# A change to a kernel

A Trainium2 kernel in Tile. Each change is traced through the code before it is run; then its result is given, and at the end why.

## The inputs

From the reference program:

~~~python
D_MODEL = 1024
BATCH = 1
SEQ = 512
DEPTH = 1
CHUNK = 64
N_MEM = 256
EPS = 1e-6
NEG_INF = -1e30
N_NORMS = 6
BRANCH_DIM = D_MODEL // 2
N_BRANCH = 3
HEAD_DIM = 64
A_Q_HEADS = BRANCH_DIM // HEAD_DIM
A_KV_HEADS = 2
A_GROUP = A_Q_HEADS // A_KV_HEADS
A_Q_DIM = A_Q_HEADS * HEAD_DIM
A_KV_DIM = A_KV_HEADS * HEAD_DIM
WINDOW = 128
WINDOW_CHUNKS = WINDOW // CHUNK
ATT_BLOCK = 128
SGU_CHUNK = 128
SGU_GROUPS = 4
SGU_DIM = BRANCH_DIM
SGU_GROUP_DIM = SGU_DIM // SGU_GROUPS
POOL_WINDOWS = (2, 4, 8, 16)
POOL_GROUPS = 4
POOL_DIM = BRANCH_DIM
POOL_GROUP_DIM = POOL_DIM // POOL_GROUPS
IN_SIZES = (A_Q_DIM, A_KV_DIM, A_KV_DIM, SGU_DIM, SGU_DIM, POOL_DIM, N_BRANCH * D_MODEL)
IN_DIM = A_Q_DIM + 2 * A_KV_DIM + 2 * SGU_DIM + POOL_DIM + N_BRANCH * D_MODEL
MEM_HEADS = 4
MEM_HEAD_DIM = 128
MEM_DIM = MEM_HEADS * MEM_HEAD_DIM
D_FF = 4 * D_MODEL
kernel_name = "hybrid_gated_parallel_streaming_trunk"
_drawn_inputs = setup_inputs
def setup_inputs(seed: int = 0) -> dict:
    key = jax.random.key(seed)
    ks = jax.random.split(key, 20)
    f32 = jnp.float32
    def dense(k, shape, fan_in):
        return jax.random.normal(k, shape, f32) * (fan_in ** -0.5)
    return {
        "x": jax.random.normal(ks[0], (BATCH, SEQ, D_MODEL), f32),
        "mem": jax.random.normal(ks[1], (BATCH, N_MEM, D_MODEL), f32),
        "g_norm": 1.0 + 0.1 * jax.random.normal(ks[2], (DEPTH, N_NORMS, D_MODEL), f32),
        "g_mem": 1.0 + 0.1 * jax.random.normal(ks[3], (DEPTH, D_MODEL), f32),
        "w_in": dense(ks[4], (DEPTH, D_MODEL, IN_DIM), D_MODEL),
        "attn_sinks": 0.5 * jax.random.normal(ks[5], (DEPTH, A_Q_HEADS), f32),
        "w_spatial": dense(ks[6], (DEPTH, SGU_GROUPS, SGU_CHUNK, SGU_CHUNK), SGU_CHUNK),
        "b_spatial": 1.0 + 0.1 * jax.random.normal(ks[7], (DEPTH, SGU_GROUPS, SGU_CHUNK), f32),
        "g_sgu": 1.0 + 0.1 * jax.random.normal(ks[8], (DEPTH, SGU_DIM), f32),
        "w_pool": dense(ks[9], (DEPTH, POOL_GROUPS, POOL_GROUP_DIM, POOL_GROUP_DIM), POOL_GROUP_DIM),
        "pool_scale": 1.0 + 0.1 * jax.random.normal(ks[10], (DEPTH, POOL_DIM), f32),
        "w_branch": dense(ks[11], (DEPTH, N_BRANCH, BRANCH_DIM, D_MODEL), BRANCH_DIM),
        "w_out": dense(ks[12], (DEPTH, D_MODEL, D_MODEL), D_MODEL),
        "w_q_mem": dense(ks[13], (DEPTH, D_MODEL, MEM_DIM), D_MODEL),
        "w_kv_mem": dense(ks[14], (DEPTH, D_MODEL, 2 * MEM_DIM), D_MODEL),
        "w_o_mem": dense(ks[15], (DEPTH, MEM_DIM, D_MODEL), MEM_DIM),
        "w_up": dense(ks[16], (DEPTH, D_MODEL, D_FF), D_MODEL),
        "w_down": dense(ks[17], (DEPTH, D_FF, D_MODEL), D_FF),
    }
def setup_inputs(seed=0):
    import zlib
    import numpy as np
    out = dict(_drawn_inputs(seed))
    spreads = {}
    factors = {'attn_sinks': 23.983}
    for name, (base, spread) in spreads.items():
        noise = np.random.default_rng([zlib.crc32(name.encode()), seed]).standard_normal(out[name].shape)
        drawn = base * np.exp(spread * noise) if base else spread * noise
        out[name] = __import__('jax').numpy.asarray(drawn.astype(out[name].dtype))
    for name, factor in factors.items():
        out[name] = (out[name] * factor).astype(out[name].dtype)
    return out
~~~

## The kernel

This version passes the check below. Parts that the changes do not touch are left out, as marked.

~~~python
import math
from contextlib import ExitStack
import numpy as np
import concourse.bass as bass
import concourse.tile as tile
from concourse import mybir
from concourse._compat import with_exitstack
F32 = mybir.dt.float32
F32R = mybir.dt.float32r
AF = mybir.ActivationFunctionType
ALU = mybir.AluOpType
AX = mybir.AxisListType
P = 128
D = 1024
S = 512
NT = S // P
KD = D // P
HALF = 256
M = 256
EPS = 1e-6
NEG = -8e30
NSLOT, NHALF, NBIG = 29, 9, 8
NRING, NMORE = 6, 2
WARM = 10
LAG = 2
FILL0 = 2
AHEAD = 4
UPK, UP0 = 4, 5
NPAIR = 4
T_Q = 0
T_K = T_Q + 4
T_V = T_K + 1
T_SV = T_V + 1
T_SU = T_SV + 4
T_PC = T_SU + 4
T_GATE = T_PC + 4
T_BR = T_GATE + 24
T_OUT = T_BR + 12
T_QM = T_OUT + 8
T_KM = T_QM + 4
T_VM = T_KM + 4
T_OM = T_VM + 4
T_UP = T_OM + 4
T_DN = T_UP + 32
START = (T_K, T_V, T_Q)
N_W = T_DN + 32
C_ID, C_MA, C_M0, C_RC = 0, 128, 384, 640
C_N = 672
V_G, V_GM, V_PS = 0, 48, 56
V_N = 60
@with_exitstack
def trunk(ctx: ExitStack, tc: tile.TileContext, xT, xt0, memT, wst, cst, vec, rows, wsp, wpl, out):
    nc = tc.nc
    tn = ctx.enter_context(tc.tile_pool(name="tn", bufs=1))
    per = ctx.enter_context(tc.tile_pool(name="per", bufs=1))
    wp = ctx.enter_context(tc.tile_pool(name="wp", bufs=1))
    sl = ctx.enter_context(tc.tile_pool(name="sl", bufs=1))
    pp = ctx.enter_context(tc.tile_pool(name="pp", bufs=8, space=bass.MemoryType.PSUM))
    cs = per.tile([P, C_N], F32, name="cs")
    vc = per.tile([P, 64], F32, name="vc")[:, :V_N]
    ident = cs[:, C_ID:C_ID + P]
    ones = tn.tile([P, 1], F32, name="ones")
    mhalf = tn.tile([P, 4], F32, name="mhalf")
    def slot(name, dt=F32, shape=None):
        return sl.tile(shape or [P, S], dt, name=name, tag="slot", bufs=NSLOT)
    late = []
    def half(name):
        return late[0].tile([P, HALF], F32, name=name, tag="half", bufs=NHALF)
    def tiny(name, bufs=3):
        return tn.tile([P, 4], F32, name=name, tag=name, bufs=bufs)
    def pair(name, shape=None):
        return slot(name + "h", F32R, shape), slot(name + "l", F32R, shape)
    def pair_of(pool, name):
        return tuple(pool.tile([P, S], F32R, name=name + z, tag="act", bufs=2 * KD) for z in "hl")
    def bank(name="ps"):
        return pp.tile([P, 512], F32, name=name, tag="ps")
    keep = tc.keep_in_program_order
    def mm(*args, **kw):
        keep(nc.tensor.matmul(*args, **kw))
    def turn(o, i):
        keep(nc.tensor.transpose(o, i, ident))
    wdma = {}
    nparts = [0]
    def parts_of(name, shape=None):
        nparts[0] += 1
        pool, n = (late[0], NMORE) if late and nparts[0] % 4 == 0 else (wp, NRING)
        return tuple(pool.tile(shape or [P, 1024], F32R, name=f"w{c}{name}", tag=f"w{c}", bufs=n) for c in ("hi", "lo"))
    def wraw(i):
        return wp.tile([P, 1024], F32, name=f"wraw{i}", tag="wraw", bufs=2)
    def wtiles(i):
        return wraw(i), *parts_of(i)
    def wtile(i, fence=()):
        raw, hi, lo = wtiles(i)
        wdma[i] = nc.sync.dma_start(raw, wst[i]).ins
        with ExitStack() as c:
            for ins in fence:
                c.enter_context(tc.issue_after(ins))
            split(hi, lo, raw)
        return hi, lo
    def after(i, dst, src):
        with tc.issue_after(wdma[i]):
            nc.sync.dma_start(dst, src)
    def free(ins):
        return ins
    def split(hi, lo, src, order=free):
        return (order(nc.scalar.copy(hi, src)).ins,
                order(nc.vector.tensor_tensor(lo, src, hi.bitcast(F32), op=ALU.subtract)).ins)
    def split_scaled(hi, lo, src, g, order=free):
        order(nc.scalar.activation(hi, src, AF.Identity, scale=g))
        order(nc.vector.scalar_tensor_tensor(lo, src, g, hi.bitcast(F32), op0=ALU.mult, op1=ALU.subtract))
    def mm3(o, a, b, first, last):
        mm(o, lhsT=a[0], rhs=b[0], start=first, stop=False)
        mm(o, lhsT=a[0], rhs=b[1], start=False, stop=False)
        mm(o, lhsT=a[1], rhs=b[0], start=False, stop=last)
    def blk(w, j, n=P):
        return tuple(z[:, j * n:(j + 1) * n] for z in w)
    def cut(act, lo, hi):
        return tuple(z[:, lo:hi] for z in act)
    def halfcut(hf):
        return hf * HALF, (hf + 1) * HALF
    def gemm(w, act, j0, nk, ps, lo=0, hi=S):
        for k in range(nk):
            mm3(ps, blk(w, j0 + k), cut(act[k], lo, hi), k == 0, k == nk - 1)
    def sqacc(sacc, src, first, n, eng=None, order=free):
        if first:
            order(nc.scalar.activation(sacc, src, AF.Square))
        else:
            sq = half("sq") if n == HALF else slot("sq")
            order(nc.scalar.activation(sq, src, AF.Square))
            order((eng or nc.vector).tensor_tensor(sacc, sacc, sq, op=ALU.add))
    class Rstd:
        def __init__(self, sacc, n, dim=D):
            self.t = n // P
            ps = bank()
            for i in range(self.t):
                mm(ps[:, i:i + 1], lhsT=sacc[:, i * P:(i + 1) * P], rhs=ones, start=True, stop=True)
            ms, self.rs = tiny("ms"), tiny("rs", 4)
            nc.vector.tensor_scalar(ms[:, :self.t], ps[:, :self.t], 1.0 / dim, EPS, op0=ALU.mult, op1=ALU.add)
            nc.gpsimd.tensor_tensor(self.rs[:, :self.t], ms[:, :self.t], mhalf[:, :self.t], op=ALU.pow)
        def spread(self):
            ps = bank()
            for i in range(self.t):
                mm(ps[:, i * P:(i + 1) * P], lhsT=self.rs[:, i:i + 1].broadcast_to([P, P]), rhs=ident,
                   start=True, stop=True)
            return ps[:, :self.t * P]
        def copied(self):
            n = self.t * P
            t = half("rb") if n == HALF else slot("rb")
            self.end = nc.vector.tensor_copy(t, self.spread()).ins
            return t
    with ExitStack() as c1:
        a = c1.enter_context(tc.tile_pool(name="a", bufs=1))
        def whole(name, dt=F32, shape=None):
            return a.tile(shape or [P, 4, HALF], dt, name=name, tag="s", bufs=8)
        rows2 = [a.tile([P, 2, S], F32, name=f"xr{i}", tag="wq", bufs=4) for i in range(4)]
        prob = {0: whole("s0")}
        warm, ps = slot("warm"), bank()
# ... lines 158 to 160 left out
        for _ in range(WARM):
# ... lines 162 to 164 left out
        sink = tn.tile([P, 8], F32, name="sink")
        raw = {i: wtiles(START[i]) for i in range(3)}
        order = [("x", 0), ("w", 0, 0, 256), ("w", 1, 0, 256), ("x", 1), ("x", 2), ("w", 0, 256, 512), ("w", 1, 256, 512),
                 ("x", 3), ("w", 0, 512, 1024), ("w", 1, 512, 1024), ("x", 4), ("x", 5), ("x", 6), ("x", 7)]
# ... lines 169 to 190 left out
        def block(i, w=None, fence=()):
            ps = bank()
            gemm(w or wtile(i, fence), xg, 0, KD, ps)
            return ps
        def scaled(ps, name):
            t = slot(name)
            nc.vector.tensor_tensor(t, ps, rb0, op=ALU.mult)
            return t
# ... lines 199 to 207 left out
        def slot1(name, dt=F32, shape=None):
            return a.tile(shape or [P, S], dt, name=name, tag="slot1", bufs=4)
# ... lines 210 to 218 left out
        def quad(name, dt=F32R):
            return a.tile([P, 4, S], dt, name=name, tag="y", bufs=4)
        yah, yal = quad("yah"), quad("yal")
        nsink = tn.tile([P, 8], F32, name="nsink")
# ... lines 223 to 227 left out
        def products(n):
            ks = max(n - 1, 0) * P
            ps = {(h, bp): bank() for bp in range(2) for h in range(2)}
            for b in range(4):
                for x, y, z in ((0, 0, 0), (0, 1, 1), (1, 0, 2)):
                    for h in range(2):
                        r = slice(h * 64, (h + 1) * 64)
                        mm(ps[h, b // 2][:, b % 2 * 256:(b % 2 + 1) * 256], lhsT=q[b][x][r, n * P:(n + 1) * P],
                           rhs=kk[y][r, ks:ks + 256], start=z == 0, stop=z == 2)
            for h in range(2):
                raws[2 * n + h] = [ps[h, bp] for bp in range(2)]
# ... lines 239 to 257 left out
        def normalised(i):
            es, den, rd = stats[i]
            nc.vector.tensor_tensor(den, den, es, op=ALU.add)
            nc.vector.reciprocal(rd, den)
            for b in range(4):
                z = prob[i][:, b, :]
                nc.scalar.activation(z, z, AF.Identity, scale=rd[:, b:b + 1])
        def turned(i):
            n, h = units[i]
            ptr[i] = tuple(whole(f"t{i}{z}", F32R, [P, 2, S]) for z in "hl")
            for kb in range(2 if n else 1):
                pt = bank()
                for b in range(4):
                    turn(pt[:, b * P:(b + 1) * P], prob[i][:, b, kb * P:(kb + 1) * P])
                ends[i] = split(*(z[:, kb, :] for z in ptr[i]), pt)
        def mixed(i):
            n, h = units[i]
            r = slice(h * 64, (h + 1) * 64)
            ks = max(n - 1, 0)
            po = bank()
            nb = 2 if n else 1
            for kb in range(nb):
                mm3(po, (vh[:, ks + kb, :], vl[:, ks + kb, :]), tuple(z[:, kb, :] for z in ptr[i]), kb == 0, kb == nb - 1)
            po4 = po[r].rearrange("p (b i) -> p b i", b=4)
            split(yah[r, :, n * P:(n + 1) * P], yal[r, :, n * P:(n + 1) * P], po4)
        def fence(j):
            i = j - FILL0 - AHEAD
            if i >= 0:
                return exps[min(i, len(exps) - 1)], maxed[min(i, len(exps) - 1)]
            return qend if j > 1 else (r0.end,)
        ssv = tn.tile([P, NT], F32, name="ssv")
        vn, wsv = [], []
        def vgate(t):
            if not wsv:
                wsv.extend(wtile(T_SV + i, fence(8 + i)) for i in range(4))
            ps = bank()
            for k in range(KD):
                mm3(ps, cut(xg[k], t * P, (t + 1) * P), blk(wsv[k // 2], k % 2, 512), k == 0, k == KD - 1)
            vn.append(ps)
        def vgelu(t):
            gv = slot1(f"gv{t}")
            nc.scalar.activation(gv, vn[t], AF.Gelu_apprx_tanh, scale=r0.rs[:, t:t + 1])
            nc.scalar.activation(slot("sq"), gv, AF.Square, accum_out=ssv[:, t:t + 1])
            vn[t] = gv
        c, u = quad("c", F32), quad("u", F32)
        def into(z, g, i, j):
            nc.vector.tensor_tensor(z[:, g, :], block(i, None, fence(j)), rb0, op=ALU.mult)
# ... lines 305 to 358 left out
        nc.gpsimd.tensor_tensor(rsv, msv, mhalf, op=ALU.pow)
        def sub(o, p, q):
            nc.vector.tensor_tensor(o, p, q, op=ALU.subtract)
        def add(o, p, q):
            nc.vector.tensor_tensor(o, p, q, op=ALU.add)
        def mul(o, p, q):
            nc.vector.tensor_tensor(o, p, q, op=ALU.mult)
        def each(y):
            return [tuple(z[:, b, :] for z in y) for b in range(4)]
        ys = {0: each((yah, yal))}
        ncr = tn.tile([P, NT], F32, name="nrs")
        nc.vector.tensor_scalar_mul(ncr, r0.rs, -1.0)
        xs = {i: tuple(whole(f"x{i}{z}", F32R) for z in "hl") for i in (5, 7, 6, 3)}
        def quarters(j):
# ... lines 373 to 377 left out
            a0, a1, b0, b1 = lo[:, :, :HALF], lo[:, :, HALF:], hi[:, :, :HALF], hi[:, :, HALF:]
            def cast(i, src, sign=None):
                h, l = (z[:, 2 * j:2 * j + 2, :] for z in xs[i])
                if sign:
                    split_scaled(h, l, src, sign)
                else:
                    split(h, l, src)
# ... lines 385 to 391 left out
            cast(3, b0)
        def block_of(i, j, tb):
            t = slice(tb * P, (tb + 1) * P)
            if i in xs:
                return tuple(z[:, j, t] for z in xs[i])
            hf, k = {1: (0, j), 2: (0, 4 + j), 4: (1, 4 + j)}[i]
            return tuple(z[:, hf * HALF + tb * P:hf * HALF + (tb + 1) * P] for z in xg[k])
        wq, sg, acc, pss = {}, {}, {}, {}
        def quarter(n, ab, of="wq"):
            got = []
            for pp in range(2):
                t = (a.tile([P, 1024], F32, name=f"wq{ab}", tag="wq", bufs=4) if of == "wq" else wraw(f"q{ab}"))
                nc.sync.dma_start(t, wst[T_GATE + 8 * n + 2 * ab + pp])
                got.append(t)
            return got
        def gathered(n):
            wq[0], wq[1] = quarter(n, 0), quarter(n, 1)
        def plus(q, n, ab):
            for pp in range(2):
                nc.gpsimd.dma_start(q[pp], wst[T_GATE + 8 * n + 2 * ab + pp], accum_op=ALU.add)
# ... lines 412 to 441 left out
        GROUP = {1: "y", 6: "y", 7: "y", 4: "y", 5: "z", 3: "z", 2: "x"}
        AT = {1: (0, 0), 2: (0, 0), 6: (0, 1), 3: (0, 1), 7: (1, 1), 4: (1, 0)}
        def gproduct(n, i, ws):
            for tb in range(2):
                g = GROUP[i]
# ... lines 447 to 469 left out
                if i in (2, 3, 4, 7):
                    nc.scalar.activation(z, ps if i == 4 else z, AF.Sigmoid, scale=(ncr if cc else r0.rs)[:, t:t + 1])
                    if n == 0:
                        mul(acc[t, cc], acc[t, cc], z)
        def bunit(n, cc, t, ws):
            ps = bank()
            for b in range(4):
                mm3(ps, cut(ys[n][b], t * P, (t + 1) * P), cut(ws[b // 2], b % 2 * 512, b % 2 * 512 + 512), b == 0, b == 3)
            if n == 0:
                acc[t, cc] = slot(f"acc{t}{cc}")
                nc.scalar.copy(acc[t, cc], ps)
            else:
                z = sg[t, cc]
                mul(z, z, ps)
                add(acc[t, cc], acc[t, cc], z)
        def bready(n, cc):
            return [wtile(T_BR + 4 * n + 2 * cc + p) for p in range(2)]
        def spatial():
            yb = quad("ybh"), quad("ybl")
            ys[1] = each(yb)
            for g in range(4):
                ps = bank()
                for n in range(NT):
                    mm(ps[:, n * P:(n + 1) * P], lhsT=vn[n][:, g * P:(g + 1) * P], rhs=wsT[:, g, :], start=True, stop=True)
                t = slot(f"sp{g}")
                nc.vector.tensor_tensor(t.rearrange("p (n i) -> p n i", n=NT), ps.rearrange("p (n i) -> p n i", n=NT),
                                        bsp[:, g:g + 1, :].broadcast_to([P, NT, P]), op=ALU.add)
                mul(t, t, u[:, g, :])
                split(*ys[1][g], t)
        def pooled():
            ps = [bank() for _ in range(4)]
            for g in range(4):
                mm(ps[g], lhsT=wpool[:, g, :], rhs=c[:, g, :], start=True, stop=True)
            yc = quad("ych"), quad("ycl")
            ys[2] = each(yc)
            for g in range(4):
                split_scaled(*ys[2][g], ps[g], vc[:, V_PS + g:V_PS + g + 1])
        mg = []
        def merged(hf):
            if not mg:
                mg.extend(pair(f"mg{k}") for k in range(KD))
# ... lines 511 to 523 left out
        G = [1, 5, 2, 6, 7, 4, 3]
        steps = [("B", 0, 0), ("B", 0, 1), ("S",), ("P",)] + [("G", 0, i) for i in G] + [("G", 1, i) for i in G] + [
            ("B", 1, 0), ("B", 1, 1)] + [("G", 2, i) for i in G] + [("E", 0), ("E", 1)]
        got = {}
        def prepare(st):
            if st == ("B", 0, 1):
                quarters(0)
                for t in range(NT):
                    nc.vector.scalar_tensor_tensor(vn[t], vn[t], rsv[:, t:t + 1], gsg, op0=ALU.mult, op1=ALU.mult)
            if st == ("S",):
                quarters(1)
                gathered(0)
            if st[0] == "B":
                return bready(*st[1:])
            if st[0] == "G":
                return gready(*st[1:])
            if st[0] == "E":
                return bready(2, st[1])
# ... lines 542 to 562 left out
    late.append(ctx.enter_context(tc.tile_pool(name="late", bufs=1)))
    x, xend = {}, {}
    def gvec(i, k):
        return vc[:, V_G + i * KD + k:V_G + i * KD + k + 1]
    def rstd(ss, name):
        ms, rs = tiny("ms")[:, 0:1], tiny(name, NT)[:, 0:1]
        nc.vector.scalar_tensor_tensor(ms, ss[:, 0:1], EPS, ss[:, 1:2], op0=ALU.add, op1=ALU.add)
        nc.gpsimd.tensor_tensor(rs, ms, mhalf[:, 0:1], op=ALU.pow)
        return rs
    def squares(ss, c, src):
        nc.scalar.activation(slot("sq"), src, AF.Square, scale=1.0 / 32, accum_out=ss[:, c:c + 1])
    def residual(t, ss, yg):
        rs = rstd(ss, "ry")
        for c in range(2):
            xend[t] = nc.vector.scalar_tensor_tensor(x[t][c], yg[c], rs, x[t][c], op0=ALU.mult, op1=ALU.add).ins
    def factor(t):
        ss = tiny("sx")
        for c in range(2):
            squares(ss, c, x[t][c])
        return rstd(ss, "rx")
    def by_channel(hf, dst, gi):
        for k in range(0, KD, 2):
            pt = bank()
# ... lines 586 to 596 left out
    with ExitStack() as c2:
        m = c2.enter_context(tc.tile_pool(name="m", bufs=1))
        def big(name, dt=F32, shape=None):
            return m.tile(shape or [P, 4, HALF], dt, name=name, tag="big", bufs=NBIG)
# ... lines 601 to 604 left out
        def fetched(k):
            mt[k] = half(f"mt{k}")
            nc.gpsimd.dma_start(mt[k], memT[k * P:(k + 1) * P, :])
        def memory(k):
            if k + 4 < KD:
                fetched(k + 4)
            split_scaled(*mx[k], mt[k], vc[:, V_GM + k:V_GM + k + 1])
            sqacc(ssm, mt[k], k == 0, M, nc.gpsimd)
        for k in range(4):
            fetched(k)
        def grow(name, at):
            g = big(name, F32, [P, 1024])
            nc.gpsimd.dma_start(g, rows[0:1, at:at + 1024].broadcast_to([P, 1024]))
            return g
# ... lines 619 to 621 left out
        def projected(c, t):
            ps = bank()
            for k in range(KD):
                mm3(ps, cut(mg[k], t * P, (t + 1) * P), blk(wout[c, k // 2], k % 2, 512), k == 0, k == KD - 1)
            if c == 0:
                sss[t] = tiny("sy", NT)
            squares(sss[t], c, ps)
            ygs[t, c] = slot("yg") if c else yg0[t // 2][:, t % 2, :]
            mul(ygs[t, c], ps, g1[:, c * 512:(c + 1) * 512])
            if c:
                residual(t, sss[t], (ygs[t, 0], ygs[t, 1]))
# ... lines 633 to 656 left out
        def keys(h):
            ps = bank()
            gemm(wtile(T_KM + h), mx, 0, KD, ps[:, :M], 0, M)
            t = half("kt")
            nc.vector.tensor_tensor(t, ps[:, :M], rbm, op=ALU.mult)
            kend.append(split(*(z[:, h % 2, :] for z in km[h // 2]), t))
# ... lines 663 to 669 left out
        rsc = [tn.tile([P, NT], F32, name=f"rsc{i}") for i in range(2)]
# ... lines 671 to 674 left out
        def act(name, shape=None, dt=F32R):
            return m.tile(shape or [P, S], dt, name=name, tag="act", bufs=2 * KD)
        def queries(*hs):
            w, ps = [wtile(T_QM + h) for h in hs], [bank() for h in hs]
            for k in range(KD):
                for z, p in zip(w, ps):
                    mm3(p, blk(z, k), xm[k], k == 0, k == KD - 1)
            for h, p in zip(hs, ps):
                qm[h] = pair(f"qm{h}")
                qend[h] = split(*qm[h], p)
# ... lines 685 to 700 left out
        def values(t):
            if not wvm:
                wvm.extend(wtile(T_VM + i, ()) for i in range(4))
            ps = bank()
            for k in range(KD):
                mm3(ps, cut(mx[k], t * P, (t + 1) * P), blk(wvm[k // 2], k % 2, 512), k == 0, k == KD - 1)
            vm[t] = pair(f"vm{t}")
            split_scaled(*vm[t], ps, rm.rs[:, t:t + 1])
        def mturned(h):
            for kb in range(2):
                pt = bank()
                for t in range(NT):
                    turn(pt[:, t * P:(t + 1) * P], sx[h][t // 2][:, t % 2, kb * P:(kb + 1) * P])
                ptm[h, kb] = (act(f"p{h}{kb}h"), act(f"p{h}{kb}l")) if h < 2 else pair(f"p{h}{kb}")
                split(*ptm[h, kb], pt)
        def mmixed(h):
            po = bank()
            for kb in range(2):
                mm3(po, cut(vm[kb], h * P, (h + 1) * P), ptm[h, kb], kb == 0, kb == 1)
            om[h] = act(f"om{h}h"), act(f"om{h}l")
            oend[h] = split(*om[h], po)
# ... lines 722 to 765 left out
    with ExitStack() as c3:
        f = c3.enter_context(tc.tile_pool(name="f", bufs=1))
        dr = c3.enter_context(tc.tile_pool(name="dr", bufs=1, space=bass.MemoryType.DRAM))
        rel = {}
        def relu2(ps, i, lo, hi):
            g, a, j = i // 8, i % 8 // 4, i % 4
            if (g, a) not in rel:
                rel[g, a] = f.tile([P, NPAIR, S], F32, name=f"r{g}{a}", tag="r", bufs=2)
            z = rel[g, a][:, j, lo:hi]
            nc.scalar.activation(z, ps[:, :hi - lo], AF.Relu)
            nc.scalar.activation(z, z, AF.Square)
        def whole(name):
            return f.tile([P, 1024], F32, name=name, tag="q", bufs=8)
        qs = {}
        def loads(g, *quarters):
            for ab in quarters:
                for pp in range(2):
                    i = T_DN + 8 * g + 4 * ab[0] + 2 * ab[1] + pp
                    qs[g, ab, pp] = whole(f"q{ab[0]}{ab[1]}")
                    wdma[i] = nc.sync.dma_start(qs[g, ab, pp], wst[i]).ins
                    if ab == (0, 1):
                        nc.gpsimd.dma_start(qs[g, ab, pp], wst[i + 4], accum_op=ALU.add)
        wup = [wtile(T_UP + i, oend[2 + i // 2] if i < 4 else ()) for i in range(UP0)]
        pss = [bank() for _ in range(UPK)]
        for k in range(KD):
            for j in range(UPK):
                mm3(pss[j][:, :HALF], blk(wup[j], k), cut(xf[k], 0, HALF), k == 0, k == KD - 1)
        for i in range(UPK):
            relu2(pss[i], i, 0, HALF)
        by_channel(1, xf, 4)
        for j in range(UPK, UP0):
            ps = bank()
            gemm(wup[j], xf, 0, KD, ps[:, :HALF], 0, HALF)
            relu2(ps, j, 0, HALF)
        loads(0, (0, 0), (0, 1))
        for j in range(UP0):
# ... lines 802 to 804 left out
        xd = dr.tile([S, D], F32, name="xd")
# ... lines 806 to 808 left out
        rq, rq32 = (tn.tile([P, NT], F32, name=z) for z in ("rq", "rq32"))
        for t in range(NT):
            rx = factor(t)
            nc.vector.tensor_tensor(rq[:, t:t + 1], rx, rx, op=ALU.mult)
        nc.vector.tensor_scalar_mul(rq32, rq, 1.0 / 32)
        def up(i, w):
            ps = bank()
            gemm(w, xf, 0, KD, ps)
            relu2(ps, i, 0, S)
        acc, sums = {}, {}
        def sub(o, p, q):
            nc.vector.tensor_tensor(o, p, q, op=ALU.subtract)
        def add(o, p, q):
            nc.vector.tensor_tensor(o, p, q, op=ALU.add)
        def halves(g, a):
            return rel[g, a][:, :, :HALF], rel[g, a][:, :, HALF:]
        def parts(src, name):
            act = parts_of(f"a{name}", [P, NPAIR, HALF])
            split(*act, src)
            return act
        def ready(g, i):
            def q(ab, pp):
                return qs[g, ab, pp]
            def new(name):
                sums[g, name] = f.tile([P, NPAIR, HALF], F32, name=name, tag="s", bufs=2)
                return sums[g, name]
            def plus(ab, of):
                for pp in range(2):
                    nc.gpsimd.dma_start(q(ab, pp), wst[T_DN + 8 * g + 4 * of[0] + 2 * of[1] + pp],
                                        accum_op=ALU.add)
            a0, a1 = halves(g, 0)
            if i == 1:
                first, second = a0, (0, 0)
            if i == 7:
                first, second = new("s3"), (0, 1)
                sub(first, a0, a1)
            if i > 1 and i != 7:
                b0, b1 = halves(g, 1)
            if i == 5:
                first, second = new("s1"), (0, 0)
                sub(first, b1, a1)
            if i == 6:
                first, second = new("s2"), (0, 0)
                add(first, sums[g, "s1"], a0)
            if i == 4:
                first, second = b1, (0, 0)
            if i == 3:
                first, second = sums[g, "s2"], (1, 1)
                sub(first, first, b0)
            if i == 2:
                first, second = b0, (1, 0)
            act, ws = parts(first, i), []
            for pp in range(2):
                w = parts_of(f"b{i}")
                split(*w, q(second, pp))
                ws.append(w)
            if i in (1, 5, 6):
                plus((0, 0), {1: (0, 1), 5: (1, 1), 6: (1, 0)}[i])
            return act, ws
        def product(g, i, act, ws):
            for tb in range(2):
                ps = bank()
                for j in range(NPAIR):
                    mm3(ps, tuple(z[:, j, tb * P:(tb + 1) * P] for z in act), cut(ws[j // 2], j % 2 * 512, j % 2 * 512 + 512),
                        j == 0, j == NPAIR - 1)
                if g == 0:
                    acc[i, tb] = (slot(f"m{i}{tb}") if i not in (1, 7) else
                                  f.tile([P, S], F32, name=f"m{i}{tb}", tag="m", bufs=4))
                    nc.scalar.copy(acc[i, tb], ps)
                else:
                    add(acc[i, tb], acc[i, tb], ps)
        RESULT = {(0, 0): 2, (0, 1): 3, (1, 0): 4, (1, 1): 7}
        def combine():
            for tb in range(2):
                p = {n: acc[n, tb] for n in range(1, 8)}
                add(p[2], p[2], p[1])
                sub(p[6], p[6], p[1])
                sub(p[7], p[6], p[7])
                sub(p[4], p[4], p[7])
                sub(p[7], p[7], p[5])
                sub(p[5], p[6], p[5])
                sub(p[3], p[5], p[3])
        xt, gy = {}, []
        def down(a, act, ws):
            finish = None
            for t in range(NT):
                hf, tb = divmod(t, 2)
                got, last = [], t == NT - 1
                order = keep if a and t >= NT - 2 else free
                for lo, hi in ((0, 512), (512, 896), (896, 1024)) if a and last else ((0, 512), (512, 1024)):
                    n, c = hi - lo, lo // 512
                    ps = bank()[:, :n]
                    for j in range(4):
                        x2 = cut(act[j], t * P, (t + 1) * P) if a else tuple(z[:, j, tb * P:(tb + 1) * P] for z in act[hf])
                        mm3(ps, x2, cut(ws[j], lo, hi), j == 0, j == 3)
                    yv = acc[RESULT[hf, c], tb][:, lo - 512 * c:hi - 512 * c]
                    if a and hi == D:
                        gain(got[0], order)
                    order(nc.vector.tensor_tensor(yv, yv, ps, op=ALU.add))
                    if a:
                        s2 = tiny("s2")[:, 0:1]
                        nc.scalar.activation(slot("sq")[:, :n], yv, AF.Square, scale=rq32[:, t:t + 1], accum_out=s2)
                        got.append((lo, hi, yv, slot("yg")[:, :n], s2))
                        if finish and lo == 0:
                            finish()
                if a:
                    finish = ended(t, got, order)
                    if last:
                        finish()
        def gain(part, order):
            lo, hi, yv, yg, _ = part
            c = lo // 512
            order(nc.vector.tensor_tensor(yg, yv, gy[c][:, lo - 512 * c:hi - 512 * c], op=ALU.mult))
        def ended(t, got, order):
            rs, rr, ms = tiny("rst", 2)[:, 0:1], tiny("rr", 2)[:, 0:1], tiny("m2")[:, 0:1]
            order(nc.vector.scalar_tensor_tensor(ms, got[0][4], EPS, got[1][4], op0=ALU.add, op1=ALU.add))
            gain(got[1], order)
            if len(got) > 2:
                m2, ms = ms, tiny("m2")[:, 0:1]
                order(nc.vector.tensor_tensor(ms, got[2][4], m2, op=ALU.add))
            nc.gpsimd.tensor_tensor(rs, ms, mhalf[:, 0:1], op=ALU.pow)
            if len(got) > 2:
                gain(got[2], order)
            def finish():
                order(nc.vector.tensor_tensor(rr, rs, rq[:, t:t + 1], op=ALU.mult))
                for lo, hi, yv, yg, _ in got:
                    order(nc.vector.scalar_tensor_tensor(yv, yg, rr, xt[t][:, lo:hi], op0=ALU.mult, op1=ALU.add))
                    if hi % 512 == 0:
                        hf, tb = divmod(t, 2)
                        nc.sync.dma_start(out[t * P:(t + 1) * P, hi - 512:hi], acc[RESULT[hf, hi // 512 - 1], tb])
            return finish
        steps = [("U", 5), ("U", 6), ("M", 0, 1), ("U", 7), ("M", 0, 7)]
        for g in range(3):
            u = 8 * g + 8
            if g:
                steps += [("U", u - 4), ("U", u - 3), ("M", g, 1), ("U", u - 2), ("U", u - 1), ("M", g, 7)]
            steps += [("U", u), ("M", g, 5), ("U", u + 1), ("M", g, 6), ("U", u + 2), ("M", g, 4), ("U", u + 3),
                      ("M", g, 3), ("M", g, 2)]
        steps += [("C",)] + [("U", i) for i in range(28, 32)] + [("D", 0), ("D", 1)]
        def prepare(st):
            if st[0] == "U":
                return wtile(T_UP + st[1])
            if st[0] == "D":
                a = st[1]
                if a == 0:
                    gy.extend(slot(f"gy{c}") for c in range(2))
                    for c in range(2):
                        nc.sync.dma_start(gy[c], rows[0:1, 1032 + c * 512:1032 + (c + 1) * 512].broadcast_to([P, 512]))
                if a == 0:
                    act = [tuple(f.tile([P, NPAIR, HALF], F32R, name=f"e{c}", tag="q", bufs=8) for c in "hl")
                           for _ in range(2)]
                    for z, src in zip(act, halves(3, a)):
                        split(*z, src)
                else:
                    act = [pair(f"e{j}") for j in range(4)]
                    for j in range(4):
                        split(*act[j], rel[3, a][:, j, :])
                ws = [wtile(T_DN + 24 + 4 * a + j) for j in range(4)]
                if a == 0:
                    for t in range(NT):
                        xt[t] = whole(f"xt{t}")
                        nc.sync.dma_start(xt[t], xd[t * P:(t + 1) * P, :])
                return act, ws
            if st[0] == "M":
                g, i = st[1:]
                if st[1:] == (0, 1):
                    loads(0, (1, 1), (1, 0))
                got = ready(g, i)
                if i == 4 and g < 2:
                    loads(g + 1, (0, 0), (0, 1))
                if i == 2 and g < 2:
                    loads(g + 1, (1, 1), (1, 0))
                return got
        got = {}
        for n in range(-2, len(steps)):
            if n >= 0 and steps[n] == ("D", 0):
                got[n + 1] = prepare(steps[n + 1])
            if n + 2 < len(steps) and n + 2 != len(steps) - 1:
                got[n + 2] = prepare(steps[n + 2])
            if n < 0:
                continue
            st = steps[n]
            if st[0] == "U":
                up(st[1], got.pop(n))
            elif st[0] == "M":
                product(st[1], st[2], *got.pop(n))
            elif st[0] == "C":
                combine()
            else:
                down(st[1], *got.pop(n))
def _stationary(w, cols):
    k = w.shape[0] // P
    return [np.ascontiguousarray(w[:, c].reshape(k, P, P).transpose(1, 0, 2)).reshape(P, k * P) for c in cols]
def _stream(w_in, w_branch, w_out, w_q_mem, w_kv_mem, w_o_mem, w_up, w_down):
# ... lines 1003 to 1005 left out
    moving = lambda w: [np.ascontiguousarray(w[2 * i * P:2 * (i + 1) * P].reshape(2, P, 512).transpose(1, 0, 2))
                        .reshape(P, 1024) for i in range(4)]
    two = lambda w, k, c: np.concatenate([w[(k + j) * P:(k + j + 1) * P, c * 512:(c + 1) * 512] for j in range(2)], axis=1)
    t = _stationary(w_in, heads + blocks(512, 2))
    t += moving(w_in[:, 1280:1792])
    t += _stationary(w_in, blocks(768, 4))
    t += _stationary(w_in, blocks(1792, 4))
    for n in range(3):
        w = w_in[:, 2304 + n * D:2304 + (n + 1) * D]
        t += [two(w, 4 * a + 2 * p, c) for a in range(2) for c in range(2) for p in range(2)]
    for n in range(3):
        wb = w_branch[n]
        if n == 0:
            wb = wb[np.concatenate(heads)]
        t += [two(wb, 2 * p, c) for c in range(2) for p in range(2)]
    t += [two(w_out, 2 * p, c) for c in range(2) for p in range(4)]
    t += _stationary(w_q_mem, blocks(0, 4))
    t += _stationary(w_kv_mem, blocks(0, 4))
    t += moving(w_kv_mem[:, 512:])
    t += [two(w_o_mem, 2 * p, c) for c in range(2) for p in range(2)]
    t += _stationary(w_up, blocks(0, 32))
    t += [two(w_down, 8 * g + 4 * a + 2 * p, c) for g in range(3) for a in range(2) for c in range(2) for p in range(2)]
    t += [w_down[i * P:(i + 1) * P] for i in range(24, 32)]
    return np.stack(t)
def _constants():
    c = np.zeros((P, C_N), np.float32)
    c[:, C_ID:C_ID + P] = np.eye(P)
    q = np.arange(P)[:, None] // 64
    k = np.arange(256)[None, :] // 64
    c[:, C_MA:C_MA + 256] = np.where((k <= q + 2) & (k >= q), 0.0, NEG)
    c[:, C_M0:C_M0 + 256] = np.where(k <= q, 0.0, NEG)
    c[:, C_RC:C_RC + 16] = 1.0 / (np.arange(16) + 1.0)
    return c
def kernel(**inputs):
# ... lines 1040 to 1058 left out
    args = [nc.dram_tensor(k, a.shape, mybir.dt.from_np(a.dtype), kind="ExternalInput").ap()
            for k, a in arrays.items()]
    args.append(nc.dram_tensor("out", (S, D), F32, kind="ExternalOutput").ap())
# ... lines 1062 to 1066 left out
~~~

## The check

Each version is built for the chip and then run in the instruction-level simulator with its race detector on. The run must end, and the outputs must be finite and agree with the reference within bounds. A version can fail by a data race, a semaphore race, a deadlock, NaN or inf, wrong values, a read of memory that it has not written, or a refusal by the build. The simulator fills memory that was never written with NaN and refuses most reads of bytes that still belong to an earlier tile. Tile gives a tile its slot at its first write; tiles of one tag take their slots in the order in which the code first writes them, while other ready work may be reordered; a deadlock over slots is found when the kernel is built.

## Change 1, to the kernel above

~~~diff
--- before.py
+++ after.py
@@ -26,7 +26,8 @@
 FILL0 = 2
 AHEAD = 4
 UPK, UP0 = 4, 5
-NPAIR = 4
+NPAIR = (2, 4, 4, 4)
+FIRST = (0, 4, 12, 20, 28)
 T_Q = 0
 T_K = T_Q + 4
 T_V = T_K + 1
@@ -768,23 +769,28 @@
         dr = c3.enter_context(tc.tile_pool(name="dr", bufs=1, space=bass.MemoryType.DRAM))
         rel = {}
         def relu2(ps, i, lo, hi):
-            g, a, j = i // 8, i % 8 // 4, i % 4
-            if (g, a) not in rel:
-                rel[g, a] = f.tile([P, NPAIR, S], F32, name=f"r{g}{a}", tag="r", bufs=2)
-            z = rel[g, a][:, j, lo:hi]
+            r, j = divmod(i, 4)
+            if r not in rel:
+                rel[r] = f.tile([P, 4, S], F32, name=f"r{r}", tag="r", bufs=2)
+            z = rel[r][:, j, lo:hi]
             nc.scalar.activation(z, ps[:, :hi - lo], AF.Relu)
             nc.scalar.activation(z, z, AF.Square)
         def whole(name):
             return f.tile([P, 1024], F32, name=name, tag="q", bufs=8)
         qs = {}
+        def tiles_of(g, ab):
+            n = NPAIR[g] // 2
+            at = T_DN + FIRST[g] + (2 * ab[0] + ab[1]) * n
+            return range(at, at + n)
         def loads(g, *quarters):
             for ab in quarters:
-                for pp in range(2):
-                    i = T_DN + 8 * g + 4 * ab[0] + 2 * ab[1] + pp
-                    qs[g, ab, pp] = whole(f"q{ab[0]}{ab[1]}")
-                    wdma[i] = nc.sync.dma_start(qs[g, ab, pp], wst[i]).ins
+                qs[g, ab] = []
+                for pp, i in enumerate(tiles_of(g, ab)):
+                    q = whole(f"q{ab[0]}{ab[1]}")
+                    qs[g, ab].append(q)
+                    wdma[i] = nc.sync.dma_start(q, wst[i]).ins
                     if ab == (0, 1):
-                        nc.gpsimd.dma_start(qs[g, ab, pp], wst[i + 4], accum_op=ALU.add)
+                        nc.gpsimd.dma_start(q, wst[tiles_of(g, (1, 1))[pp]], accum_op=ALU.add)
         wup = [wtile(T_UP + i, oend[2 + i // 2] if i < 4 else ()) for i in range(UP0)]
         pss = [bank() for _ in range(UPK)]
         for k in range(KD):
@@ -821,21 +827,20 @@
         def add(o, p, q):
             nc.vector.tensor_tensor(o, p, q, op=ALU.add)
         def halves(g, a):
-            return rel[g, a][:, :, :HALF], rel[g, a][:, :, HALF:]
-        def parts(src, name):
-            act = parts_of(f"a{name}", [P, NPAIR, HALF])
+            n = NPAIR[g]
+            r, j = divmod(FIRST[g] + a * n, 4)
+            return rel[r][:, j:j + n, :HALF], rel[r][:, j:j + n, HALF:]
+        def parts(g, src, name):
+            act = tuple(z[:, :NPAIR[g], :] for z in parts_of(f"a{name}", [P, 4, HALF]))
             split(*act, src)
             return act
         def ready(g, i):
-            def q(ab, pp):
-                return qs[g, ab, pp]
             def new(name):
-                sums[g, name] = f.tile([P, NPAIR, HALF], F32, name=name, tag="s", bufs=2)
+                sums[g, name] = f.tile([P, 4, HALF], F32, name=name, tag="s", bufs=2)[:, :NPAIR[g], :]
                 return sums[g, name]
             def plus(ab, of):
-                for pp in range(2):
-                    nc.gpsimd.dma_start(q(ab, pp), wst[T_DN + 8 * g + 4 * of[0] + 2 * of[1] + pp],
-                                        accum_op=ALU.add)
+                for q, i in zip(qs[g, ab], tiles_of(g, of)):
+                    nc.gpsimd.dma_start(q, wst[i], accum_op=ALU.add)
             a0, a1 = halves(g, 0)
             if i == 1:
                 first, second = a0, (0, 0)
@@ -848,19 +853,19 @@
                 first, second = new("s1"), (0, 0)
                 sub(first, b1, a1)
             if i == 6:
-                first, second = new("s2"), (0, 0)
-                add(first, sums[g, "s1"], a0)
+                first, second = sums[g, "s1"], (0, 0)
+                add(first, first, a0)
             if i == 4:
                 first, second = b1, (0, 0)
             if i == 3:
-                first, second = sums[g, "s2"], (1, 1)
+                first, second = sums[g, "s1"], (1, 1)
                 sub(first, first, b0)
             if i == 2:
                 first, second = b0, (1, 0)
-            act, ws = parts(first, i), []
-            for pp in range(2):
+            act, ws = parts(g, first, i), []
+            for q in qs[g, second]:
                 w = parts_of(f"b{i}")
-                split(*w, q(second, pp))
+                split(*w, q)
                 ws.append(w)
             if i in (1, 5, 6):
                 plus((0, 0), {1: (0, 1), 5: (1, 1), 6: (1, 0)}[i])
@@ -868,9 +873,9 @@
         def product(g, i, act, ws):
             for tb in range(2):
                 ps = bank()
-                for j in range(NPAIR):
+                for j in range(NPAIR[g]):
                     mm3(ps, tuple(z[:, j, tb * P:(tb + 1) * P] for z in act), cut(ws[j // 2], j % 2 * 512, j % 2 * 512 + 512),
-                        j == 0, j == NPAIR - 1)
+                        j == 0, j == NPAIR[g] - 1)
                 if g == 0:
                     acc[i, tb] = (slot(f"m{i}{tb}") if i not in (1, 7) else
                                   f.tile([P, S], F32, name=f"m{i}{tb}", tag="m", bufs=4))
@@ -889,32 +894,28 @@
                 sub(p[5], p[6], p[5])
                 sub(p[3], p[5], p[3])
         xt, gy = {}, []
-        def down(a, act, ws):
+        def down(act, ws):
             finish = None
             for t in range(NT):
                 hf, tb = divmod(t, 2)
                 got, last = [], t == NT - 1
-                order = keep if a and t >= NT - 2 else free
-                for lo, hi in ((0, 512), (512, 896), (896, 1024)) if a and last else ((0, 512), (512, 1024)):
+                order = keep if t >= NT - 2 else free
+                for lo, hi in ((0, 512), (512, 896), (896, 1024)) if last else ((0, 512), (512, 1024)):
                     n, c = hi - lo, lo // 512
                     ps = bank()[:, :n]
                     for j in range(4):
-                        x2 = cut(act[j], t * P, (t + 1) * P) if a else tuple(z[:, j, tb * P:(tb + 1) * P] for z in act[hf])
-                        mm3(ps, x2, cut(ws[j], lo, hi), j == 0, j == 3)
+                        mm3(ps, cut(act[j], t * P, (t + 1) * P), cut(ws[j], lo, hi), j == 0, j == 3)
                     yv = acc[RESULT[hf, c], tb][:, lo - 512 * c:hi - 512 * c]
-                    if a and hi == D:
+                    if hi == D:
                         gain(got[0], order)
                     order(nc.vector.tensor_tensor(yv, yv, ps, op=ALU.add))
-                    if a:
-                        s2 = tiny("s2")[:, 0:1]
-                        nc.scalar.activation(slot("sq")[:, :n], yv, AF.Square, scale=rq32[:, t:t + 1], accum_out=s2)
-                        got.append((lo, hi, yv, slot("yg")[:, :n], s2))
-                        if finish and lo == 0:
-                            finish()
-                if a:
-                    finish = ended(t, got, order)
-                    if last:
+                    s2 = tiny("s2")[:, 0:1]
+                    nc.scalar.activation(slot("sq")[:, :n], yv, AF.Square, scale=rq32[:, t:t + 1], accum_out=s2)
+                    got.append((lo, hi, yv, slot("yg")[:, :n], s2))
+                    if finish and lo == 0:
                         finish()
+                finish = ended(t, got, order)
+            finish()
         def gain(part, order):
             lo, hi, yv, yg, _ = part
             c = lo // 512
@@ -937,53 +938,42 @@
                         hf, tb = divmod(t, 2)
                         nc.sync.dma_start(out[t * P:(t + 1) * P, hi - 512:hi], acc[RESULT[hf, hi // 512 - 1], tb])
             return finish
-        steps = [("U", 5), ("U", 6), ("M", 0, 1), ("U", 7), ("M", 0, 7)]
-        for g in range(3):
-            u = 8 * g + 8
-            if g:
-                steps += [("U", u - 4), ("U", u - 3), ("M", g, 1), ("U", u - 2), ("U", u - 1), ("M", g, 7)]
-            steps += [("U", u), ("M", g, 5), ("U", u + 1), ("M", g, 6), ("U", u + 2), ("M", g, 4), ("U", u + 3),
-                      ("M", g, 3), ("M", g, 2)]
-        steps += [("C",)] + [("U", i) for i in range(28, 32)] + [("D", 0), ("D", 1)]
+        steps = [("M", 0, 1), ("U", 5), ("M", 0, 5), ("M", 0, 7), ("M", 0, 6), ("U", 6), ("M", 0, 4), ("M", 0, 3), ("U", 7),
+                 ("M", 0, 2)]
+        for g in range(1, 4):
+            u = FIRST[g] + 4
+            steps += [("U", u), ("U", u + 1), ("M", g, 1), ("U", u + 2), ("U", u + 3), ("M", g, 7), ("U", u + 4), ("M", g, 5)]
+            if g < 3:
+                steps += [("U", u + 5), ("M", g, 6), ("U", u + 6), ("M", g, 4), ("U", u + 7), ("M", g, 3), ("M", g, 2)]
+        steps += [("M", 3, 6), ("M", 3, 4), ("M", 3, 3), ("M", 3, 2), ("C",), ("U", 29), ("U", 30), ("U", 31)] + [("D",)]
         def prepare(st):
             if st[0] == "U":
                 return wtile(T_UP + st[1])
             if st[0] == "D":
-                a = st[1]
-                if a == 0:
-                    gy.extend(slot(f"gy{c}") for c in range(2))
-                    for c in range(2):
-                        nc.sync.dma_start(gy[c], rows[0:1, 1032 + c * 512:1032 + (c + 1) * 512].broadcast_to([P, 512]))
-                if a == 0:
-                    act = [tuple(f.tile([P, NPAIR, HALF], F32R, name=f"e{c}", tag="q", bufs=8) for c in "hl")
-                           for _ in range(2)]
-                    for z, src in zip(act, halves(3, a)):
-                        split(*z, src)
-                else:
-                    act = [pair(f"e{j}") for j in range(4)]
-                    for j in range(4):
-                        split(*act[j], rel[3, a][:, j, :])
-                ws = [wtile(T_DN + 24 + 4 * a + j) for j in range(4)]
-                if a == 0:
-                    for t in range(NT):
-                        xt[t] = whole(f"xt{t}")
-                        nc.sync.dma_start(xt[t], xd[t * P:(t + 1) * P, :])
+                gy.extend(slot(f"gy{c}") for c in range(2))
+                for c in range(2):
+                    nc.sync.dma_start(gy[c], rows[0:1, 1032 + c * 512:1032 + (c + 1) * 512].broadcast_to([P, 512]))
+                act = [pair(f"e{j}") for j in range(4)]
+                for j in range(4):
+                    split(*act[j], rel[FIRST[4] // 4][:, j, :])
+                ws = [wtile(T_DN + FIRST[4] + j) for j in range(4)]
+                for t in range(NT):
+                    xt[t] = whole(f"xt{t}")
+                    nc.sync.dma_start(xt[t], xd[t * P:(t + 1) * P, :])
                 return act, ws
             if st[0] == "M":
                 g, i = st[1:]
                 if st[1:] == (0, 1):
                     loads(0, (1, 1), (1, 0))
                 got = ready(g, i)
-                if i == 4 and g < 2:
+                if i == 4 and g < 3:
                     loads(g + 1, (0, 0), (0, 1))
-                if i == 2 and g < 2:
+                if i == 2 and g < 3:
                     loads(g + 1, (1, 1), (1, 0))
                 return got
         got = {}
         for n in range(-2, len(steps)):
-            if n >= 0 and steps[n] == ("D", 0):
-                got[n + 1] = prepare(steps[n + 1])
-            if n + 2 < len(steps) and n + 2 != len(steps) - 1:
+            if n + 2 < len(steps):
                 got[n + 2] = prepare(steps[n + 2])
             if n < 0:
                 continue
@@ -995,7 +985,7 @@
             elif st[0] == "C":
                 combine()
             else:
-                down(st[1], *got.pop(n))
+                down(*got.pop(n))
 def _stationary(w, cols):
     k = w.shape[0] // P
     return [np.ascontiguousarray(w[:, c].reshape(k, P, P).transpose(1, 0, 2)).reshape(P, k * P) for c in cols]
@@ -1024,8 +1014,9 @@
     t += moving(w_kv_mem[:, 512:])
     t += [two(w_o_mem, 2 * p, c) for c in range(2) for p in range(2)]
     t += _stationary(w_up, blocks(0, 32))
-    t += [two(w_down, 8 * g + 4 * a + 2 * p, c) for g in range(3) for a in range(2) for c in range(2) for p in range(2)]
-    t += [w_down[i * P:(i + 1) * P] for i in range(24, 32)]
+    t += [two(w_down, FIRST[g] + NPAIR[g] * a + 2 * p, c) for g in range(4) for a in range(2) for c in range(2)
+          for p in range(NPAIR[g] // 2)]
+    t += [w_down[i * P:(i + 1) * P] for i in range(FIRST[4], 32)]
     return np.stack(t)
 def _constants():
     c = np.zeros((P, C_N), np.float32)
~~~

### Trace

1. The diff, in order.
 - `NPAIR` becomes (2, 4, 4, 4) and `FIRST` = (0, 4, 12, 20, 28) is new.
 - `relu2`: `rel` is keyed by `i // 4`; tag "r", 2 bufs, 8192 bytes per partition.
 - `tiles_of`, `loads`: `wst` indices, `qs` lists, tag "q" (8 bufs), `wdma` keys.
 - `halves`, `parts`, `ready`: slices of `rel`; tags "s" (2) and "whi"/"wlo"; s2 is replaced by s1 updated in place.
 - `product`: the trip count over j, two PSUM banks per call.
 - `down`: a single pass, with the `a` argument gone.
 - `steps`: new order, with a third full M group and one D step.
 - `prepare`: D allocates gy, four `pair`s, four `wtile`s and xt; the "q"-tagged e tiles are gone. `loads` now runs for g up to 3.
 - Main loop: the late preparation of the last step is removed, as is the guard `n + 2 != len(steps) - 1`.
 - `_stream`: the order of the `w_down` tiles.

2. Host stream against `tiles_of`. For g=0, a and c run over 2 and p over 1, giving 4 tiles at offsets 0..3. Groups 1 to 3 give 8 each, at 4..11, 12..19 and 20..27. Then `range(FIRST[4], 32)` gives 4 tiles at 28..31, for a total of 32, which matches `N_W = T_DN + 32`. The index within a group is (2a+c)·n+p, and `tiles_of` starts at `(2 * ab[0] + ab[1]) * n`. For g=3, (1,1): 20+6 = 26, 27. For g=0, (1,1): offset 3, with weight rows k=2 and 3. The two sides agree.

3. Activation halves. g=0: `divmod(0,4)` and `divmod(2,4)` give `rel[0]` columns 0:2 and 2:4, i.e. up tiles 0,1 and 2,3. g=1: rel[1], rel[2]. g=2: rel[3], rel[4]. g=3: rel[5], rel[6]. D takes `rel[FIRST[4] // 4]` = rel[7], up tiles 28..31. `parts` slices [P,4,256] to [P,2,256] for g=0, the shape of its source. `product` then uses j=0,1 with `ws[0]` only, and `ready` fills one w from the one q in the list. Shapes match.

4. Are the q sums in the right state when 5 precedes 7 in g=0? After 1, q00 gains (0,1). Product 5 reads it, then it gains (1,1). Product 6 reads it, then it gains (1,0), and 4 reads it. Product 7 reads only (0,1), loaded with (1,1) added. Swapping 5 and 7 changes nothing. The additions come from `wst` in DRAM, not from another q tile.

5. s1 in place. M5 writes b1−a1 and its `split` reads it; M6 adds a0 and splits; M3 subtracts b0 and splits. These are the values s1 and s2 held before. Each rewrite comes after the earlier split in code, so Tile orders it. Per group the allocations are s1 and s3. A later group's tile takes the slot of a tile whose last read, at M3 or M7, is already coded. Two bufs suffice.

6. Tag "q". g=0 takes 4 slots, the first load of g=1 takes 4 more, and its second load reuses the four of g=0, whose last reader is the split inside `ready(0, 2)`, called before that load. In g=1, `loads(2, (0,0), (0,1))` follows `ready(1, 4)`, when q00 and q01 have had their last reads. The xt tiles finally take g=3's first four. No cycle.

7. Could the weight ring deadlock? Every fourth call of `parts_of` uses the pool of 2 and the others use 6, so at most 8 parts are held at once. The run M35, M36, M34 prepares 9 parts, and M34's last one waits for M35's first. M35's matmuls need only their own parts and banks, and nothing of M34. This resolves.

8. Tag "r" with two slots. rel[2] is first written by U8, at step 10. Group 0's last read of rel[0] is in prepare(M02), at n=7. rel[3] is first written by U12, at step 16, and prepare(M16) reads a0 of rel[1] at n=17. That is later in code, but `add(first, first, a0)` needs only s1 and rel[1], not the relu of U12, so the vector add can proceed while the relu waits. No cycle is visible. For g=3, U28 is followed by M35 and M36, so prepare(M36) runs at U28's own trip, before its body; rel[5] has then had all its reads coded.

9. Are group inputs written before their preparation? M11 is step 12, prepared at n=10; U7 ran at 8. M15 is step 17, prepared at n=15; U11 ran at 14. M35 is prepared at M37's trip, after U27. These hold. For g=0, up tiles 0..3 have their first half from the printed `relu2(pss[i], i, 0, HALF)`; the second half rests on the loop `for j in range(UP0):`, whose body is left out.

10. The same question for D. The list ends `("C",), ("U", 29), ("U", 30), ("U", 31)] + [("D",)]`. With L = `len(steps)`, D is L−1, U31 is L−2, U30 is L−3, U29 is L−4. The loop does `if n + 2 < len(steps): got[n + 2] = prepare(steps[n + 2])` and only afterwards `up(st[1], got.pop(n))`. At n = L−3 it therefore runs prepare(D) before the body of U30, and U31's body comes one trip later still.

11. What does prepare(D) read at that point? `for j in range(4): split(*act[j], rel[FIRST[4] // 4][:, j, :])`, i.e. rel[7] columns 0..3. Column 0 was written by U28 and column 1 by U29 at n = L−4. Column 2 is written by `up(30)` later in the same trip, and column 3 by `up(31)` at n = L−2. The reads of columns 2 and 3 precede their only writers in program order.

12. Can Tile put those writes first? It derives dependencies from code order, so a read followed by a write is kept as write-after-read: relu 30 waits for the split. No printed line adds an opposite edge. The old loop kept D1 out with `n + 2 != len(steps) - 1` and prepared it at `steps[n] == ("D", 0)`, after U31; that pair of lines is removed. Every schedule reads the columns early.

13. What do the bytes hold? rel[7] takes a slot at U28's first write. With two bufs and rel[6] live, that is the slot rel[5] had. Columns 2 and 3 still carry rel[5]'s bytes, finite squares of group 3, which no instruction has written under rel[7]. The simulator refuses such a read.

14. Remaining places. `down` forms rs through `ended` and calls `finish()` after the loop, where t = 3; the finish of each earlier t is called in the next t at `lo == 0`. `RESULT` and `combine` are untouched, and C follows M32. `wdma` no longer holds T_DN+2 and T_DN+3 before the left-out lines near `xd`; whether those use such a key is not visible and is not guessed at. The new operands are SBUF slices of the kinds already used; space does not grow.

15. Weighing. Weight order, slices, sums and rings hold. The early preparation of D is certain on every schedule: the splits for j=2 and j=3 read parts of rel[7] before any write. It should be met as a refused read of another tile's bytes, before any wrong value could reach `out`. The forecast is a failure by such a read.

Verdict before the run: it reads memory that it has not written, or goes out of bounds (chance of passing: 3 in 100).

### Result

The version read memory that it had not written, or went out of bounds.

~~~text
RuntimeError: Attempt to read data for sbuf tensor r7_6379 (id: 1014) accessed memory that's potentially conflicting with
  - r5_5794 (line 774, id: 933)
~~~

## Why change 1 failed

Another version passed the same check. Against the failing version (the hunks that bear on the fault; one other is left out):

~~~diff
--- before.py
+++ after.py
@@ -945,7 +949,7 @@
             steps += [("U", u), ("U", u + 1), ("M", g, 1), ("U", u + 2), ("U", u + 3), ("M", g, 7), ("U", u + 4), ("M", g, 5)]
             if g < 3:
                 steps += [("U", u + 5), ("M", g, 6), ("U", u + 6), ("M", g, 4), ("U", u + 7), ("M", g, 3), ("M", g, 2)]
-        steps += [("M", 3, 6), ("M", 3, 4), ("M", 3, 3), ("M", 3, 2), ("C",), ("U", 29), ("U", 30), ("U", 31)] + [("D",)]
+        steps += [("M", 3, 6), ("U", 29), ("M", 3, 4), ("U", 30), ("U", 31), ("M", 3, 3), ("M", 3, 2)] + [("D",)]
         def prepare(st):
             if st[0] == "U":
                 return wtile(T_UP + st[1])
@@ -953,14 +957,11 @@
                 gy.extend(slot(f"gy{c}") for c in range(2))
                 for c in range(2):
                     nc.sync.dma_start(gy[c], rows[0:1, 1032 + c * 512:1032 + (c + 1) * 512].broadcast_to([P, 512]))
-                act = [pair(f"e{j}") for j in range(4)]
-                for j in range(4):
-                    split(*act[j], rel[FIRST[4] // 4][:, j, :])
                 ws = [wtile(T_DN + FIRST[4] + j) for j in range(4)]
                 for t in range(NT):
                     xt[t] = whole(f"xt{t}")
                     nc.sync.dma_start(xt[t], xd[t * P:(t + 1) * P, :])
-                return act, ws
+                return ws
             if st[0] == "M":
                 g, i = st[1:]
                 if st[1:] == (0, 1):
@@ -980,12 +981,15 @@
             st = steps[n]
             if st[0] == "U":
                 up(st[1], got.pop(n))
+                if st[1] >= FIRST[4]:
+                    eh.append(pair(f"e{st[1]}"))
+                    split(*eh[-1], rel[7][:, st[1] - FIRST[4], :])
             elif st[0] == "M":
                 product(st[1], st[2], *got.pop(n))
-            elif st[0] == "C":
-                combine()
+                if st[1] == 3:
+                    combine(st[2])
             else:
-                down(*got.pop(n))
+                down(eh, got.pop(n))
 def _stationary(w, cols):
     k = w.shape[0] // P
     return [np.ascontiguousarray(w[:, c].reshape(k, P, P).transpose(1, 0, 2)).reshape(P, k * P) for c in cols]
~~~

`prepare(("D",))` runs `split(*act[j], rel[FIRST[4] // 4][:, j, :])` for j = 0..3. That tile is rel[7], and its columns are written by U28 to U31. The list ends U29, U30, U31, D, and the loop runs `got[n + 2] = prepare(steps[n + 2])` before `up(st[1], got.pop(n))`. D is therefore prepared in U30's trip, before the bodies of U30 and U31, so columns 2 and 3 are read before any write under r7.

Tag "r" has two slots, so r7 takes the slot of r5, and the message names exactly this pair. It does not print the column; the j = 2 read is likely the first refused.

In the failing diff, the removed `n + 2 != len(steps) - 1` and the late prepare at `("D", 0)` had protected the last step.

The repair takes the splits out of `prepare` and does each one right after `up` of the same tile. That is a cure. The new step order also puts U31 before M33, the trip that prepares D, so it would be enough by itself.

The deciding rule comes from the code (program order fixes which value a read gets) and the stated check (no read of another tile's bytes). A chip would be harmed: e2 and e3 would hold r5's old squares and `down` would multiply them (not run).

The trace in hindsight. The forecast was right. Steps 10 to 13 decided it: with 57 steps, D is at 56 and is prepared at n = 54, U30's trip. Step 13 also named rel[5] as the old owner, which the message confirms.

Step 1 is false in "with a third full M group": the old `for g in range(3)` already ran three groups at `NPAIR = 4`. The new code keeps three of width 4 and adds group 0 of width 2, four groups in all.

Step 9, on the second half of up tiles 0 to 3, and step 14, on `wdma` near `xd`, rest on left-out lines. The printed hunks of the passing version leave the loads, widths and buffer counts of steps 2 to 7 as they were, which supports those closures in the simulator. One hunk is not shown, and the new order puts U29 between M36 and M34, so the exact run of step 7 is not repeated there.

To carry over. When a change merges or reorders steps in a loop that prepares two steps ahead, check for each preparation that every column it reads has been written by a body already run in code order, above all where a guard for the last step is removed.
